# A change to a kernel

A Trainium2 kernel in raw Bass. Each change is traced through the code before it is run; then its result is given, and at the end why.

## The inputs

From the reference program:

~~~python
D_MODEL = 1024
BATCH = 1
SEQ = 512
DEPTH = 1
MIX_WIDTH = D_MODEL
HEAD_DIM = 64
ATT_WIDTH = MIX_WIDTH // 2
ATT_HEADS = ATT_WIDTH // HEAD_DIM
IDX_HEADS = 4
IDX_DIM = HEAD_DIM
TOPK_MAX = 256
Q_BLOCK = 128
ROPE_THETA = 10000.0
INDEXER_SCALE = (IDX_HEADS ** -0.5) * (IDX_DIM ** -0.5)
SSD_WIDTH = MIX_WIDTH - ATT_WIDTH
SSD_HEAD_DIM = 64
SSD_HEADS = SSD_WIDTH // SSD_HEAD_DIM
SSD_GROUPS = 2
D_STATE = 64
CONV_WIDTH = 4
CONV_CH = SSD_WIDTH + 2 * SSD_GROUPS * D_STATE
CHUNK = 128
N_GROUPS_MOE = 4
EXPERTS_PER_GROUP = 4
N_EXPERTS = N_GROUPS_MOE * EXPERTS_PER_GROUP
TOP_K_IN_GROUP = 2
EXPERT_FF = 256
ALPHA = (2 * DEPTH) ** 0.25
BETA = (8 * DEPTH) ** -0.25
LN_EPS = 1e-5
IN_SPLIT_SIZES = (ATT_WIDTH, HEAD_DIM, HEAD_DIM, IDX_HEADS * IDX_DIM, IDX_DIM, IDX_HEADS, SSD_WIDTH, CONV_CH, SSD_HEADS)
IN_WIDTH = sum(IN_SPLIT_SIZES)
IN_SPLIT_POINTS = tuple(int(v) for v in np.cumsum(IN_SPLIT_SIZES)[:-1])
DEPTH_2 = 2
MEM_LEN = 256
RNN_WIDTH = D_MODEL
def setup_inputs(seed=0):
    out = dict(first_inputs(seed))
    for name, value in second_inputs(seed + 1).items():
        if name != "x":
            out[name + "_2"] = value
    return out
def setup_inputs(seed=0):
    import zlib
    import numpy as np
    out = dict(_drawn_inputs(seed))
    spreads = {}
    factors = {'conv_b': 5.777,
     'b_route_group': 18.599,
     'b_route_expert': 8.0,
     'conv_b_2': 6.6,
     'b_rg_2': 200.0,
     'b_ig_2': 64.0,
     'sinks_2': 24.508}
    for name, (base, spread) in spreads.items():
        noise = np.random.default_rng([zlib.crc32(name.encode()), seed]).standard_normal(out[name].shape)
        drawn = base * np.exp(spread * noise) if base else spread * noise
        out[name] = jnp.asarray(drawn.astype(out[name].dtype))
    for name, factor in factors.items():
        out[name] = (out[name] * factor).astype(out[name].dtype)
    return out
~~~

## The kernel

This version passes the check below. Parts that the changes do not touch are left out, as marked.

~~~python
from contextlib import ExitStack
import numpy as np
import concourse.bass as bass
from concourse import mybir
ALU = mybir.AluOpType
ACT = mybir.ActivationFunctionType
F32 = mybir.dt.float32
F32R = mybir.dt.float32r
AX = mybir.AxisListType
P = 128
T = 512
NT = T // P
D = 1024
KD = D // P
HD = 64
# ... lines 16 to 18 left out
A_HEADS, I_HEADS, TOPK = 8, 4, 128
# ... lines 20 to 41 left out
PHASE_SEMS = ("params_landed", "act_link", "dve_link",
# ... lines 43 to 47 left out
              "scores", "scores_read", "maxima", "probs", "sink_exp", "probs_t", "probs_t_copied", "values", "values_read",
# ... lines 49 to 92 left out
def build(nc, A, out):
    KB = 1024
    top = [(nc.sbuf_base + 63) // 64 * 64]
    def place(name, shape, dtype=F32, offset=None):
        size = 4 * int(np.prod(shape[1:]))
        if offset is None:
            offset, top[0] = top[0], (top[0] + size + 63) // 64 * 64
        else:
            offset = arena + offset * KB
        return nc.alloc_sbuf_tensor_at(name, shape, dtype, offset=offset)
# ... lines 103 to 112 left out
    tap_bias = place("tap_bias", [P, KD])
    gate_bias = place("gate_bias", [P, 2, KD])
    lam = place("lam", [P, 8, KD])
    sink = place("sink", [P, Q_HEADS2])
    stats = place("stats", [P, NT, 2, 6])
# ... lines 118 to 127 stand in the diff
    short = place("short", [P, 1])
    sp = place("sp", [P, 8, 32])
    dt_raw = place("dt_raw", [P, 32])
    dt_a = place("dt_a", [P, 32])
    head_in = place("head_in", [P, 4, 8])
# ... lines 133 to 142 left out
    for name, width in CONSTS:
        consts[name] = const[:, at:at + width]
        at += width
    ident = consts["ident"]
    ps = nc.alloc_psum_tensor("ps", [P, 8, 512], F32)
# ... lines 148 to 150 left out
    sc1 = place("sc1", [P, 2, 2, T], F32, 46)
    pt1 = place("pt1", [P, 2, 2, T], F32, 54)
    ot1 = place("ot1", [P, NT, D], F32, 62)
    vt1 = place("vt1", [P, NT, HD], F32, 78)
# ... lines 155 to 178 left out
    sc2 = place("sc2", [P, 2, 2, 256], F32, 26)
    pt2 = place("pt2", [P, 2, 2, 256], F32, 30)
# ... lines 181 to 193 left out
    mt = place("mt", [P, 2, D], F32, 0)
# ... lines 195 to 208 left out
    UNITS1 = [(i, p) for i in range(NT) for p in range(A_HEADS // 2)]
    UNITS2 = [(i, p) for i in range(NT) for p in range(Q_HEADS2 // 2)]
    UNITS3 = [(i, p) for i in range(NT) for p in range(X_HEADS // 2)]
    def width1(unit):
        return (unit[0] + 1) * P
    def width2(unit):
# ... lines 215 to 220 stand in the diff
        s = {name: sem(name) for name in PHASE_SEMS}
        nums = sorted(v.num for v in s.values())
        assert nums == list(range(nums[0], nums[0] + len(nums)))
        phase_range = range(nums[0], nums[-1] + 1)
        raw_landed = [sem(f"raw_landed{i}") for i in range(RING)]
# ... lines 226 to 241 left out
        def f_pair(v, c0, width=256):
            for h in range(2):
                yield v[:, 4 * h:4 * h + 4, c0:c0 + width]
# ... lines 245 to 247 left out
        def slabs_first():
            w = view(A["w_in"][0])
# ... lines 250 to 256 left out
            yield from rows(view(A["w_out"][0]), range(KD))
            yield view(A["w_route"][0])
        def expert_up(e):
            for w in (A["w_gate"], A["w_up"]):
                yield from f_pair(view(w[0][e]), 0)
        def expert_down(e):
            v = view(A["w_down"][0][e])
            for h in range(2):
                yield v[:, :, 512 * h:512 * h + 512]
        def layer_slabs(l):
            w = view(A["w_in_2"][l])
            for c0 in [*range(QQ0, KK0, 256), KK0]:
                yield from f_pair(w, c0)
            for p in range(4):
                yield from f_pair(w, GATT0 + 256 * p)
                yield from f_pair(view(A["w_br_attn_2"][l]), 256 * p)
            for p in range(4):
                yield from f_pair(w, XR0 + 256 * p)
            for name in ("w_rg_2", "w_ig_2"):
                v = A[name][l].rearrange("b (k p) n -> p (b k) n", p=P)
# ... lines 277 to 280 left out
            for p in range(4):
                yield from f_pair(w, GRNN0 + 256 * p)
                yield from f_pair(view(A["w_br_rnn_2"][l]), 256 * p)
            yield from rows(view(A["w_out_2"][l]), range(KD))
            for p in range(4):
                yield from f_pair(view(A["ckv_w_2"][l]), 256 * p)
            yield from rows(view(A["ckv_w_2"][l]), range(KD), D)
            for p in range(4):
                yield from f_pair(view(A["cq_w_2"][l]), 256 * p)
            yield from rows(view(A["co_w_2"][l]), range(KD))
            wi, wo = view(A["ffn_wi_2"][l]), view(A["ffn_wo_2"][l])
# ... lines 292 to 297 left out
        def _(sync):
            slab = Count()
            def load(src):
                slot = slab.n % RING
                if slab.looped or slab.n >= RING:
                    sync.wait_ge(lo_done, slab.at(1 - RING))
                    if slab.looped:
                        sync.sem_inc(loads_begun, 1)
                k, n = src.shape[1], src.shape[2]
                sync.dma_start(w_raw[:, slot, :k * n].rearrange("p (k n) -> p k n", k=k), src)\
                    .then_inc(raw_landed[slot], 16)
                slab.n += 1
            for src in [*slabs_first(), *expert_up(0)]:
                load(src)
            assert slab.n == N_FIRST + 4
            with sync.Fori(0, EXPERTS - 1) as e:
                slab.enter(e * N_EXPERT)
                for src in [*expert_up(e + 1), *expert_down(e)]:
                    load(src)
            slab.leave()
            slab.n += (EXPERTS - 2) * N_EXPERT
            for src in expert_down(EXPERTS - 1):
                load(src)
            assert slab.n == L_BASE
            with sync.Fori(0, LAYERS) as l:
                slab.enter(l * N_LAYER)
                for src in layer_slabs(l):
                    load(src)
# ... lines 326 to 330 left out
        def _(pool):
            def low(slot, value):
                pool.wait_ge(hi_done, value)
                pool.tensor_tensor(w_lo[:, slot, :], w_raw[:, slot, :], w_hi[:, slot, :].bitcast(F32),
                                   ALU.subtract).then_inc(lo_done, 1)
# ... lines 336 to 341 left out
        def _(pe):
            slab, phase = Count(), Count()
            used_later = [False]
            def mm(o, a, b, first=True, last=True, inc=None):
                ins = pe.matmul(o, a, b, start=first, stop=last)
                if inc is not None:
                    assert not used_later[0]
                    ins.then_inc(s[inc], 1)
                elif used_later[0]:
                    ins.then_inc(slab_used, 1)
                    used_later[0] = False
                return ins
            def flip(o, a, inc=None):
                n = a.shape[0]
                ins = pe.transpose(o, a, ident[:n, :n])
                if inc is not None:
                    assert not used_later[0]
                    ins.then_inc(s[inc], 1)
                elif used_later[0]:
                    ins.then_inc(slab_used, 1)
                    used_later[0] = False
# ... lines 363 to 376 left out
            def three(o, ah, al, bh, bl, first, last, inc=None):
                mm(o, ah, bh, first, False)
                mm(o, al, bh, False, False)
                return mm(o, ah, bl, False, last, inc)
            def three_t(o, xh, xl, wh, wl, first, last, inc=None):
                mm(o, xh, wh, first, False)
                mm(o, xh, wl, False, False)
                return mm(o, xl, wh, False, last, inc)
            def pair_f(banks, xh, xl, width=256, nt=T, inc="products"):
                for h in range(2):
                    slot = take()
                    for c, m in enumerate((P, width - P)):
                        for kk in range(4):
                            k, col, end = 4 * h + kk, kk * width + c * P, kk == 3
# ... lines 391 to 408 left out
            def narrow_t(bank, width, step, inc):
                slot = take()
                for t in range(NT):
                    for k in range(KD):
                        tk, wk = slice(t * P, t * P + P), slice(k * width, k * width + width)
                        three_t(ps[:, bank, t * step:t * step + width], x_hi[:, k, tk], x_lo[:, k, tk],
# ... lines 415 to 417 left out
            def to_features(src, tiles=NT):
                for k in range(KD):
                    for t in range(tiles):
                        flip(ps[:, k, t * P:t * P + P], src[:, t, k * P:k * P + P],
                             "transposed" if t == tiles - 1 else None)
            def normed_to_features():
                flush()
                pe.wait_ge(s["summed"], NT)
                for t in range(NT):
                    pe.wait_ge(s["normalised"], t + 1)
# ... lines 428 to 459 stand in the diff
            for p in range(4):
                pair_f((2 * p, 2 * p + 1), x_hi, x_lo, 196 if p == 3 else 256)
            barrier()
            for j, c in enumerate((0, 1, 2, 3, 5, 6)):
                mm(ps[:, j, :], consts["rot1"], pf[:, c, :], inc="products")
            mm(ps[:, 6, :], consts["dup"], pf[:, 4, :], inc="products")
            mm(ps[:, 7, :], consts["duprot"], pf[:, 4, :], inc="products")
            pe.wait_ge(s["banks_read"], 1)
            mm(ps[:, 0, :], consts["dup"][:68, :], pf[:68, 7, :], inc="products")
            pe.wait_ge(s["banks_read"], 2)
            mm(ps[:, 1, :], consts["duprot"][:68, :], pf[:68, 7, :], inc="products")
            pe.wait_ge(s["banks_read"], 3)
            for t in range(NT):
                flip(ps[:, 2, t * P:t * P + P], pf[:, 4, t * P:t * P + P], "products" if t == NT - 1 else None)
            pe.wait_ge(s["banks_read"], 4)
            for t in range(NT):
                flip(ps[:, 3, t * P:t * P + 68], pf[:68, 7, t * P:t * P + P], "products" if t == NT - 1 else None)
            barrier()
            for i in range(1, NT):
                for h in range(I_HEADS):
# ... lines 480 to 482 left out
                    mm(ps[:, h, 0:(i + 1) * P], pf[b:b + HD, 5 + h // 2, i * P:i * P + P],
                       pf[b:b + HD, 7, 0:(i + 1) * P], inc="scores")
# ... lines 485 to 498 left out
            used_later[0] = True
            barrier()
            def scores1(u, unit):
                i, p = unit
                for h in range(2):
# ... lines 504 to 510 stand in the diff
                for t in range(NT):
                    flip(ps[:, c, t * P:t * P + P], xc1[:, c, t * P:t * P + P], "transposed" if t == NT - 1 else None)
            pe.wait_ge(s["sp_done"], 1)
            mm(ps[:, 5, 0:32], consts["tri"], dt_a[:, :])
            mm(ps[:, 6, 0:32], consts["one"], dt_a[:, :], inc="cumulated")
            barrier()
            for c in range(NT):
                tk = slice(c * P, c * P + P)
                for g in range(S_GROUPS):
# ... lines 520 to 523 left out
                    mm(ps[:, g, 0:P], xc1[r, 4, tk], xc1[r, 5, tk])
                    for h in range(4):
                        col = c * 8 + g * 4 + h
                        mm(ps[:, 2 + g, h * P:h * P + P], dt_a[:, col:col + 1].broadcast_to([P, P]), consts["tri"],
# ... lines 528 to 530 left out
                for g in range(S_GROUPS):
                    r = slice(HD * g, HD * g + HD)
                    mm(ps[:, 5 + 2 * g, 0:256], xc1[r, 5, tk], prev[r, :])
                    mm(ps[r, 6, 0:256], bt1[:, c, g * HD:g * HD + HD], xdec[:, c, g * 256:g * 256 + 256])
                for g in range(S_GROUPS):
                    pe.wait_ge(s["decayed"], 2 * c + g + 1)
                    for h in range(4):
                        q = (g * 4 + h) * HD
                        mm(ps[:, 4, q:q + HD], lm[:, g, h, :], xdt[:, c, q:q + HD],
                           inc="chunk_products" if (h == 3 and g == 1) else None)
            barrier()
            to_features(ot1)
# ... lines 543 to 579 left out
            with pe.Fori(0, LAYERS) as l:
# ... lines 581 to 589 left out
                for c in range(8):
                    mm(ps[:, c, :], consts["rot2"], qf[:, c, :], inc="products")
                pe.wait_ge(s["banks_read"], 1)
                mm(ps[:, 0, :], consts["rot2"], kr[:, :], inc="products")
                pe.wait_ge(s["banks_read"], 2)
                for t in range(NT):
                    flip(ps[:, 1, t * P:t * P + P], vr[:, t * P:t * P + P], "products" if t == NT - 1 else None)
                pe.wait_ge(s["turned"], 9)
                mm(ps[:, 2, :], consts["swap"], ks[:, 0, :], inc="products")
                barrier()
                def scores2(u, unit):
                    i, p = unit
                    lo, w = max(i - 1, 0) * P, width2(unit)
                    for h in range(2):
                        b = HD * h
                        mm(ps[:, 2 * (u % 2) + h, 0:w], qf[b:b + HD, p, i * P:i * P + P],
                           ks[b:b + HD, 0 if p // 4 == h else 1, lo:lo + w], inc="scores" if h == 1 else None)
                def values2(unit, h, j):
                    kv = HD * (unit[1] // 4)
                    return vt2[:, max(unit[0] - 1, 0) + j, kv:kv + HD]
                attention(UNITS2, width2, sc2, pt2, scores2, values2)
# ... lines 611 to 641 left out
                for p in range(4):
                    pair_f((2 * p, 2 * p + 1), x_hi, x_lo)
                barrier()
                gated(yh, yl)
                barrier()
# ... lines 647 to 653 stand in the diff
                    pair_f((2 * p, 2 * p + 1), mem_h, mem_l, nt=MEM)
                pe.wait_ge(s["evacuated"], 4)
                rows_t(mem_h, mem_l, KD, tiles=2)
                barrier()
                for p in range(4):
                    pair_f((2 * p, 2 * p + 1), x_hi, x_lo)
                barrier()
                def scores3(u, unit):
                    i, p = unit
                    for h in range(2):
                        for k in range(2):
                            c = 2 * (2 * p + h) + k
                            mm(ps[:, 2 * (u % 2) + h, 0:MEM], qc[:, c, i * P:i * P + P], kc[:, c, :],
                               k == 0, k == 1, "scores" if (h == 1 and k == 1) else None)
                def values3(unit, h, j):
                    head = 2 * unit[1] + h
                    return vc[:, j, 256 * head:256 * head + 256]
                attention(UNITS3, width3, sc3, pt3, scores3, values3)
# ... lines 672 to 693 left out
        def _(act):
            slab, phase = Count(), Count()
            links = [0]
            def link(ins):
                links[0] += 1
                ins.then_inc(s["act_link"], 1)
                act.wait_ge(s["act_link"], links[0])
# ... lines 701 to 706 left out
            def split(count, end=None):
                for _ in range(count):
# ... lines 709 to 714 left out
                    act.activation(w_hi[:, n % RING, :], w_raw[:, n % RING, :], ACT.Copy).then_inc(hi_done, 1)
                    slab.n += 1
            def load(*pairs):
                for dst, src in pairs:
                    act.dma_start(dst, src).then_inc(s["params_landed"], 16)
            def high_parts(hi, nt=T, affine=None):
                for k in range(KD):
                    act.wait_ge(s["transposed"], k + 1)
                    if affine is None:
                        act.activation(hi[:, k, 0:nt], ps[:, k, 0:nt], ACT.Copy).then_inc(s["hi_ready"], 1)
                        continue
                    g, b = affine(k)
                    if k >= 2:
# ... lines 728 to 755 stand in the diff
                act.wait_ge(s["sp_sum"], 1)
                act.activation(log, u, ACT.Ln).then_inc(s["sp_log"], 1)
            def per_feature(name, l):
                return A[name + "_f"][l]
            def load_norm(g, b, l):
                load((gain[:, 0, :], A[g][l].partition_broadcast(P)), (gain[:, 1, :], A[b][l].partition_broadcast(P)),
# ... lines 762 to 768 left out
            act.dma_start(const[:, :], A["tables"]).then_inc(start, 16)
            act.dma_start(res[:, :, :], A["x"][0].rearrange("(t p) d -> p t d", p=P)).then_inc(start, 16)
# ... lines 771 to 774 left out
            for j in range(8):
                m = 68 if j == 7 else P
                act.wait_ge(s["products"], j + 1)
                act.activation(pf[:m, j, :], ps[:m, j, :], ACT.Copy).then_inc(s["evacuated"], 1)
# ... lines 779 to 783 left out
            act.activation(vt1[:, :, :], tv[:, :, HD:2 * HD], ACT.Copy)
            act.wait_ge(s["products"], 12)
            tw = ps[:, 3, :].rearrange("p (t n) -> p t n", t=NT)
            act.activation(iw[:, :, :], tw[:, :, 64:68], ACT.Copy, scale=IDX_SCALE)
            barrier()
            for i in range(1, NT):
                w = (i + 1) * P
                for h in range(I_HEADS):
                    act.wait_ge(s["scores"], 4 * (i - 1) + h + 1)
# ... lines 793 to 795 left out
            for j in range(6):
                act.wait_ge(s["products"], j + 1)
                act.activation(pf[:, 8 + j, :], ps[:, j, :], ACT.Copy).then_inc(s["evacuated"], 1)
# ... lines 799 to 801 left out
            act.activation(dt_raw[:, :], ps[:, 6, 0:32], ACT.Copy)
# ... lines 803 to 805 left out
                act.activation(zt[:, t, :], ps[:, t, :], ACT.Silu)
            barrier()
            load((taps[:, :, 0:6], per_feature("conv_w", 0)),
                 (tap_bias[:, 0:6], per_feature("conv_b", 0)),
                 (head_in[:, 0, :], A["dt_bias"][0].partition_broadcast(P)),
# ... lines 811 to 817 stand in the diff
            for c in range(6):
                act.activation(xc1[:, c, :], pf[:, 8 + c, :], ACT.Identity, scale=taps[:, 3, c:c + 1],
                               bias=tap_bias[:, c:c + 1]).then_inc(s["taps0"], 1)
            act.activation(head_in[:, 3, :], head_in[:, 1, :], ACT.Exp).then_inc(s["gate_exp"], 1)
            softplus(sp[:, 2, :], sp[:, 1, :], sp[:, 4, :], sp[:, 3, :])
# ... lines 823 to 825 left out
            for c in range(4):
                act.wait_ge(s["transposed"], c + 1)
                act.activation(xt1[:, :, c * P:c * P + P], ps[:, c, :].rearrange("p (t n) -> p t n", t=NT),
                               ACT.Copy).then_inc(s["tokens_x"], 1)
            act.wait_ge(s["transposed"], 5)
            act.activation(bt1[:, :, :], ps[:, 4, :].rearrange("p (t n) -> p t n", t=NT), ACT.Copy)
            act.wait_ge(s["decay_in"], 1)
            act.activation(dec[:, 4, :], dec[:, 0, :], ACT.Exp).then_inc(s["decays"], 1)
            act.activation(dec[:, 5, :], dec[:, 3, :], ACT.Exp).then_inc(s["decays"], 1)
            act.activation(dec_t[:, :], dec[:, 2, :], ACT.Exp).then_inc(s["decays"], 1)
            barrier()
            for j in range(2 * NT):
                act.wait_ge(s["decay_masked"], j + 1)
                for h in range(4):
                    col = (j // 2) * 8 + (j % 2) * 4 + h
                    act.activation(lm[:, j % 2, h, :], lm[:, j % 2, h, :], ACT.Exp, bias=dec[:, 1, col:col + 1])\
# ... lines 842 to 848 left out
            load((route_b[:, :], A["b_route"][0].partition_broadcast(P)))
            split(7)
            deviations()
            act.wait_ge(s["params_landed"], 16 * 5)
# ... lines 853 to 855 left out
            act.activation(rt[:, :, 0:20], ps[:, 7, 0:P].rearrange("p (t n) -> p t n", t=NT)[:, :, 0:20], ACT.Copy)\
# ... lines 857 to 859 left out
            act.activation(rt[:, :, 24:28], rt[:, :, 24:28], ACT.Exp).then_inc(s["gate_exp"], 1)
            act.wait_ge(s["gate_in"], 2)
            act.activation(rt[:, :, 52:53], rt[:, :, 52:53], ACT.Exp).then_inc(s["gate_exp"], 1)
            def expert(e, after):
# ... lines 864 to 867 left out
                for c in range(2):
                    act.wait_ge(s["hidden"], 2 * e + (c + 1))
                    act.activation(eh[:, c, :], ehd[:, c, :], ACT.Copy).then_inc(s["hidden_hi"], 1)
# ... lines 871 to 881 left out
            act.wait_ge(s["params_landed"], 16 * 4)
            barrier()
            with act.Fori(0, LAYERS) as l:
                slab.enter(l * N_LAYER, l * (N_LAYER // RING))
                end = slab.n + N_LAYER
                load((taps[:, :, :], per_feature("conv_w_2", l)),
# ... lines 888 to 891 left out
                     (sink[:, :], A["sinks_2"][l].partition_broadcast(P)))
                split(RING)
                high_parts(x_hi)
                act.wait_ge(s["params_landed"], 16 * 6)
                barrier()
                for j in range(10):
                    act.wait_ge(s["products"], j + 1)
                    dst = qf[:, j, :] if j < 8 else (kr[:, :] if j == 8 else vr[:, :])
                    act.activation(dst, ps[:, j % 8, :], ACT.Copy).then_inc(s["evacuated"], 1)
                    if j % 2:
                        split(2)
                barrier()
                softplus(lam[:, 2, :], lam[:, 1, :], lam[:, 4, :], lam[:, 3, :])
                act.wait_ge(s["products"], 10)
                act.activation(vt2[:, :, :], ps[:, 1, :].rearrange("p (t n) -> p t n", t=NT), ACT.Copy)
# ... lines 907 to 913 stand in the diff
                def gates_of(p):
                    b = 4 * (p % 2)
                    for c in range(2):
                        act.wait_ge(s["products"], 4 * p + c + 1)
                        if p >= 1:
# ... lines 919 to 925 left out
                for j in range(8):
# ... lines 927 to 929 left out
                    link(act.activation(t4[:, j % 4, :], ps[:, j, :], ACT.Copy))
                    act.activation(xc2[:, j, :], t4[:, j % 4, :], ACT.Identity, scale=taps[:, 3, j:j + 1],
                                   bias=tap_bias[:, j:j + 1]).then_inc(s["taps0"], 1)
                    if j % 2:
                        split(2)
                        for i in ((j - 3, j - 2) if j >= 3 else ()):
                            act.wait_ge(s["convolved"], i + 1)
                            act.activation(yh[:, i, :], xc2[:, i, :], ACT.Copy).then_inc(s["hi_ready"], 1)
                for i in (6, 7):
                    act.wait_ge(s["convolved"], i + 1)
                    act.activation(yh[:, i, :], xc2[:, i, :], ACT.Copy).then_inc(s["hi_ready"], 1)
                barrier()
                for j in range(8):
                    act.wait_ge(s["products"], j + 1)
                    act.activation(ga[:, j, :], ps[:, j, :], ACT.Sigmoid, bias=gate_bias[:, 0, j:j + 1])\
# ... lines 945 to 947 left out
                for j in range(8):
# ... lines 949 to 951 left out
                    act.activation(vbuf[:, j % 2, :], ps[:, j, :], ACT.Sigmoid, bias=gate_bias[:, 1, j:j + 1])\
# ... lines 953 to 955 left out
                for j in range(8):
                    act.activation(t8[:, j, :], ga[:, j, :], ACT.Tanh, scale=lam[:, 6, j:j + 1])\
                       .then_inc(s["tanh_done"], 1)
                for j in range(8):
                    act.activation(ga[:, j, :], ga[:, j, :], ACT.Exp, scale=lam[:, 7, j:j + 1])\
# ... lines 961 to 965 left out
                for j in range(8):
# ... lines 967 to 970 left out
                    if j % 2:
                        split(2)
                        for i in (j - 1, j):
                            act.wait_ge(s["chunk_ready"], i + 1)
                            act.activation(yh[:, i, :], xc2[:, i, :], ACT.Copy).then_inc(s["hi_ready"], 1)
                barrier()
                for p in range(4):
                    gates_of(p)
                    for j in (2 * p, 2 * p + 1):
                        act.wait_ge(s["chunk_ready"], j + 1)
                        act.activation(mh[:, j, :], mg[:, j, :], ACT.Copy).then_inc(s["hi_ready"], 1)
# ... lines 982 to 993 stand in the diff
                    act.wait_ge(s["products"], j + 1)
                    act.activation(kc[:, j, :], ps[:, j, 0:MEM], ACT.Copy).then_inc(s["evacuated"], 1)
                    if j % 2:
                        split(2)
                split(8)
                for t in range(2):
                    act.wait_ge(s["products"], 8 + t + 1)
                    act.activation(vc[:, t, :].rearrange("p (h n) -> p h n", h=2), ps[:, 2 * t:2 * t + 2, :], ACT.Copy)
                barrier()
                for j in range(8):
                    act.wait_ge(s["products"], j + 1)
                    act.activation(qc[:, j, :], ps[:, j, :], ACT.Copy)
# ... lines 1006 to 1008 left out
                attention(UNITS3, width3, sc3, pt3)
# ... lines 1010 to 1015 left out
                act.wait_ge(s["params_landed"], 16 * 4)
                norm_high_parts()
                barrier()
                for half, (c0, n) in enumerate(FF_HALVES):
                    for p in range(n // 2):
# ... lines 1021 to 1027 left out
                        for c in range(2):
                            act.wait_ge(s["hidden"], 2 * p + c + 1)
                            act.activation(fh[:, 2 * p + c, :], fhd[:, c, :], ACT.Copy).then_inc(s["hidden_hi"], 1)
# ... lines 1031 to 1035 left out
                act.wait_ge(s["params_landed"], 16 * 4)
# ... lines 1037 to 1039 left out
        def _(dve):
            phase = Count()
            links = [0]
            def link(ins):
                links[0] += 1
                ins.then_inc(s["dve_link"], 1)
                dve.wait_ge(s["dve_link"], links[0])
# ... lines 1047 to 1055 left out
            def low_parts(hi, lo, source, nt=T, count=KD):
                for k in range(count):
                    dve.wait_ge(s["hi_ready"], k + 1)
                    dve.tensor_tensor(lo[:, k, 0:nt], source(k), hi[:, k, 0:nt].bitcast(F32), ALU.subtract)\
                       .then_inc(s["lo_ready"], 1)
            def from_banks(nt=T):
                return lambda k: ps[:, k, 0:nt]
            def from_vbuf(k):
                return vbuf[:, k % 2, :]
            def heads(v, n):
# ... lines 1066 to 1087 stand in the diff
                        dve.tensor_scalar(dst, src, scale, None, ALU.mult).then_inc(s["scores_read"], 1)
                    else:
                        dve.scalar_tensor_tensor(dst, src, scale, mask.unsqueeze(1).broadcast_to([P, 2, w]),
# ... lines 1091 to 1104 stand in the diff
                dve.tensor_tensor(mag, mag, x, ALU.max).then_inc(s["sp_in"], 1)
            def softplus_end(x, e, u, log, tmp, to):
                dve.wait_ge(s["sp_exp"], 1)
                dve.tensor_scalar(u, e, 1.0, None, ALU.add).then_inc(s["sp_sum"], 1)
                dve.wait_ge(s["sp_sum"], 1)
                link(dve.tensor_scalar(tmp, u, -1.0, None, ALU.add))
                link(dve.tensor_tensor(tmp, e, tmp, ALU.subtract))
                link(dve.reciprocal(to, u))
                link(dve.tensor_tensor(tmp, tmp, to, ALU.mult))
                dve.wait_ge(s["sp_log"], 1)
                link(dve.tensor_tensor(tmp, tmp, log, ALU.add))
                link(dve.tensor_scalar(to, x, 0.0, None, ALU.max))
                link(dve.tensor_tensor(to, to, tmp, ALU.add))
            def layer_norm(alpha, in_banks=True):
                def first(t):
                    if in_banks:
                        dve.wait_ge(s["products"], t + 1)
                        y = res[:, t, :].rearrange("p (a b) -> p a b", a=2)
                        dve.scalar_tensor_tensor(y, y, alpha, ps[:, 2 * t:2 * t + 2, :], ALU.mult, ALU.add)\
# ... lines 1124 to 1128 left out
                    dve.tensor_scalar(mv[:, t, 1:2], mv[:, t, 1:2], EPS, None, ALU.add).then_inc(s["variance"], 1)
                def second(t):
                    dve.wait_ge(s["deviation"], t + 1)
                    link(dve.reciprocal(rdev[:, t:t + 1], dev[:, t:t + 1]))
                    dve.tensor_scalar(res[:, t, :], res[:, t, :], mv[:, t, 0:1], rdev[:, t:t + 1],
                                      ALU.subtract, ALU.mult).then_inc(s["normalised"], 1)
# ... lines 1135 to 1139 left out
            def residual_gain(scale=None):
# ... lines 1141 to 1143 left out
                for t in range(NT):
                    ins = dve.tensor_tensor(res[:, t, :], res[:, t, :], gain[:, 1, :], ALU.add)
                link(ins)
                if scale is not None:
                    link(dve.tensor_scalar(res[:, :, :], res[:, :, :], scale, None, ALU.mult))
# ... lines 1149 to 1152 left out
            for j, c in enumerate((0, 1, 2, 3, 5, 6)):
# ... lines 1154 to 1157 left out
                link(dve.tensor_tensor(pf[:, c, :], rl[:, 0, :], rl[:, 1, :], ALU.add))
            for c, plain, turned, ready in ((4, 6, 7, 11), (7, 0, 1, 12)):
# ... lines 1160 to 1162 left out
                link(dve.tensor_tensor(pf[:, c, :], rl[:, 0, :], rl[:, 1, :], ALU.add))
            barrier()
            link(dve.memset(ones[:, :], 1.0))
            for i in range(1, NT):
                w = (i + 1) * P
                for h in range(I_HEADS):
# ... lines 1169 to 1173 left out
                    else:
                        dve.scalar_tensor_tensor(ix[:, i - 1, 0:w], rl[:, h, 0:w], iw[:, i, h:h + 1],
                                                 ix[:, i - 1, 0:w], ALU.mult, ALU.add).then_inc(s["relu_used"], 1)
                    dve.wait_ge(s["relu_used"], n)
                link(dve.tensor_tensor(ix[:, i - 1, w - P:w], ix[:, i - 1, w - P:w], consts["cmask"], ALU.add))
            link(dve.tensor_copy(mb[:, 0, 0:P], consts["cmask"]))
            for i in range(1, NT):
                w = (i + 1) * P
                sc, work, eq, pre = ix[:, i - 1, 0:w], ix[:, 3, 0:w], rl[:, 0, 0:w], rl[:, 1, 0:w]
                for r in range(TOPK // 8):
                    link(dve.max(top8[:, :], sc if r == 0 else work))
                    if r < TOPK // 8 - 1:
                        link(dve.match_replace(work, top8[:, :], sc if r == 0 else work, GONE))
                least = top8[:, 7:8]
                link(dve.tensor_scalar(mb[:, i, 0:w], sc, least, None, ALU.is_gt))
                link(dve.tensor_reduce(short[:, :], mb[:, i, 0:w], AX.X, ALU.add))
                link(dve.tensor_scalar(short[:, :], short[:, :], -1.0, float(TOPK), ALU.mult, ALU.add))
                link(dve.tensor_scalar(eq, sc, least, None, ALU.is_equal))
                link(dve.tensor_tensor_scan(pre, ones[:, 0:w], eq, 0.0, ALU.mult, ALU.add))
                link(dve.scalar_tensor_tensor(eq, pre, short[:, 0:1], eq, ALU.is_le, ALU.mult))
                link(dve.tensor_tensor(mb[:, i, 0:w], mb[:, i, 0:w], eq, ALU.add))
# ... lines 1195 to 1201 stand in the diff
                                   head_in[:, 0:1, :].broadcast_to([P, NT, 8]), ALU.add))
            softplus_start(x_sp, mag)
            for c in range(6):
                dve.wait_ge(s["taps0"], c + 1)
                for back in (1, 2, 3):
                    ins = dve.scalar_tensor_tensor(xc1[:, c, back:T], pf[:, 8 + c, 0:T - back], taps[:, 3 - back, c:c + 1],
                                                   xc1[:, c, back:T], ALU.mult, ALU.add)
# ... lines 1209 to 1220 left out
            dve.tensor_tensor(dec[:, 3, :], dec[:, 2, :], dec[:, 0, :], ALU.subtract).then_inc(s["decay_in"], 1)
            dve.wait_ge(s["tokens_x"], 4)
            x3, xdt3, xdec3 = (v[:, :, :].rearrange("p t (h n) -> p (t h) n", n=HD) for v in (xt1, xdt, xdec))
            link(dve.tensor_tensor(xdt3, x3, wide(dt, HD), ALU.mult))
            for t in range(NT):
                dve.tensor_tensor(heads(xsk[:, t, :], 8), heads(xt1[:, t, :], 8), wide(head_in[:, 2, :], HD), ALU.mult)
            dve.wait_ge(s["decays"], 3)
            dve.tensor_tensor(xdec3, xdt3, wide(dec[:, 5, :], HD), ALU.mult)
# ... lines 1229 to 1234 left out
            for c in range(NT):
                for g in range(S_GROUPS):
# ... lines 1237 to 1240 left out
                    dve.tensor_tensor(lm[:, g, :, :], heads(ps[:, 2 + g, :], 4),
                                      consts["cmask_t"].unsqueeze(1).broadcast_to([P, 4, P]), ALU.add)\
# ... lines 1243 to 1250 left out
                for g in range(S_GROUPS):
                    ins = dve.tensor_tensor(heads(yt[:, 256 * g:256 * g + 256], 4), heads(ps[:, 5 + 2 * g, 0:256], 4),
                                            wide(dec[:, 4, 8 * c + 4 * g:8 * c + 4 * g + 4], HD), ALU.mult)
                link(ins)
                link(dve.tensor_tensor(yt[:, :], yt[:, :], ps[:, 4, :], ALU.add))
                link(dve.tensor_tensor(heads(prev[:, :], 4), heads(prev[:, :], 4), wide(dec4[:, c, :], HD), ALU.mult))
                dve.tensor_tensor(prev[:, :], prev[:, :], ps[:, 6, 0:256], ALU.add).then_inc(s["state_ready"], 1)
                dve.wait_ge(s["state_ready"], c + 1)
                link(dve.tensor_tensor(yt[:, :], yt[:, :], xsk[:, c, :], ALU.add))
                link(dve.tensor_tensor(ot1[:, c, 512:D], yt[:, :], zt[:, c, :], ALU.mult))
                link(dve.scalar_tensor_tensor(sq[:, :], ot1[:, c, 512:D], 1.0, ot1[:, c, 512:D], ALU.mult, ALU.mult,
                                              accum_out=mv[:, c, 0:1]))
            dve.tensor_scalar(mv[:, :, 0], mv[:, :, 0], 1.0 / 512, EPS, ALU.mult, ALU.add).then_inc(s["variance"], 1)
            dve.wait_ge(s["deviation"], 1)
            link(dve.reciprocal(rdev[:, :], dev[:, :]))
            for c in range(NT):
                dve.tensor_scalar(ot1[:, c, 512:D], ot1[:, c, 512:D], rdev[:, c:c + 1], None, ALU.mult)
# ... lines 1268 to 1275 left out
            link(dve.tensor_tensor(rt[:, :, 0:20], rt[:, :, 0:20],
                                   route_b[:, :].unsqueeze(1).broadcast_to([P, NT, 20]), ALU.add))
            one4 = lambda v, n: v.broadcast_to([P, NT, n])
            def first_of_best(logits, best, onehot):
                link(dve.tensor_reduce(best, logits, AX.X, ALU.max))
                link(dve.tensor_tensor(onehot, logits, one4(best, 4), ALU.is_equal))
                link(dve.tensor_tensor(onehot, onehot, rank, ALU.mult))
                link(dve.tensor_reduce(rt[:, :, 63:64], onehot, AX.X, ALU.max))
# ... lines 1284 to 1289 left out
            dve.tensor_tensor(g_exp, g_log, one4(g_max, 4), ALU.subtract).then_inc(s["gate_in"], 1)
            e_log, e_tmp = rt[:, :, 32:36], rt[:, :, 36:40]
            link(dve.tensor_tensor(e_log, rt[:, :, 4:8], one4(rt[:, :, 28:29], 4), ALU.mult))
            for g in range(1, GROUPS):
                link(dve.tensor_tensor(e_tmp, rt[:, :, 4 + 4 * g:8 + 4 * g], one4(rt[:, :, 28 + g:29 + g], 4), ALU.mult))
                link(dve.tensor_tensor(e_log, e_log, e_tmp, ALU.add))
# ... lines 1296 to 1298 left out
            link(dve.tensor_tensor(e_tmp, e_tmp, e_log, ALU.add))
            first_of_best(e_tmp, m2, hot2)
            dve.tensor_tensor(e12, m2, m1, ALU.subtract).then_inc(s["gate_in"], 1)
            dve.wait_ge(s["gate_exp"], 2)
            gsum, w1, w2 = rt[:, :, 53:54], rt[:, :, 54:55], rt[:, :, 55:56]
            link(dve.tensor_reduce(gsum, g_exp, AX.X, ALU.add))
            link(dve.tensor_scalar(w1, e12, 1.0, None, ALU.add))
# ... lines 1306 to 1337 left out
            dve.wait_ge(s["params_landed"], 16 * 4)
# ... lines 1339 to 1341 left out
            with dve.Fori(0, LAYERS) as l:
# ... lines 1343 to 1350 left out
                for j in range(9):
                    raw, dst = (qf[:, j, :], qf[:, j, :]) if j < 8 else (kr[:, :], ks[:, 0, :])
# ... lines 1353 to 1357 left out
                    dve.tensor_tensor(dst, vbuf[:, 0, :], vbuf[:, 1, :], ALU.add).then_inc(s["turned"], 1)
# ... lines 1359 to 1412 left out
                for p in range(4):
                    b = 4 * (p % 2)
                    for c in range(2):
# ... lines 1416 to 1421 left out
                        dve.tensor_tensor(mg[:, j, :], mg[:, j, :], vbuf[:, c, :], ALU.add).then_inc(s["chunk_ready"], 1)
# ... lines 1423 to 1473 left out
                dve.wait_ge(s["params_landed"], 16 * 4)
# ... lines 1475 to 1504 left out
~~~

## The check

Each version is built for the chip and then run in the instruction-level simulator with its race detector on. The run must end, and the outputs must be finite and agree with the reference within bounds. A version can fail by a data race, a semaphore race, a deadlock, NaN or inf, wrong values, a read of memory that it has not written, or a refusal by the build. The simulator fills memory that was never written with NaN and refuses most reads of bytes that still belong to an earlier tile. The race detector takes semaphore waits and drains, with what follows from them, as order. Queue order serves between TensorE's matmuls and transposes, except in the row-tile case below; on another engine it does not order a compute instruction's write after an earlier compute instruction's read, whatever the distance. It also counts as data races, when nothing orders them, two engines on one PSUM bank and 32-partition quadrant, reads included; two matmuls from different row tiles of one tiling mode into one bank and quadrant; and two Pool instructions in which different Q7 cores both read or both write the same 16 partitions, the cores being counted from each operand's start partition. A wait on an engine's compute instruction covers its earlier compute instructions. Most reads of SBUF or PSUM bytes last written under another tensor's name are refused, padding included.

## Change 1, to the kernel above

~~~diff
--- before.py
+++ after.py
@@ -118,10 +118,10 @@
     mv = place("mv", [P, NT, 2])
     dev = place("dev", [P, NT])
     rdev = place("rdev", [P, NT])
-    nmax = place("nmax", [P, 2, 2])
-    den = place("den", [P, 2, 2])
-    esink = place("esink", [P, 2, 2])
-    rden = place("rden", [P, 2, 2])
+    nmax = place("nmax", [P, 4, 2])
+    den = place("den", [P, 4, 2])
+    esink = place("esink", [P, 4, 2])
+    rden = place("rden", [P, 4, 2])
     vbuf = place("vbuf", [P, 2, T])
     iw = place("iw", [P, NT, I_HEADS])
     top8 = place("top8", [P, 8])
@@ -215,6 +215,10 @@
         return 2 * P if unit[0] else P
     def width3(unit):
         return MEM
+    def transposed_bank(u, h, by_head):
+        return ps[:, 4 + h, :] if by_head else ps[:, 4 + u % 2, 256 * h:256 * h + 256]
+    def values_bank(u):
+        return ps[:, 6 + u % 2, :]
     with ExitStack() as ctx:
         def sem(name):
             return ctx.enter_context(nc.semaphore(name))
@@ -428,32 +432,43 @@
                     for k in range(KD):
                         flip(ps[:, k, t * P:t * P + P], res[:, t, k * P:k * P + P],
                              "transposed" if t == NT - 1 else None)
-            def attention(units, width, sc, pt, scores_of, values_of):
+            def attention(units, width, sc, pt, scores_of, values_of, by_head=False):
+                last = len(units) - 1
                 def scores(u):
+                    if u > last:
+                        return
                     if u >= 2:
                         pe.wait_ge(s["scores_read"], u - 1)
                     scores_of(u, units[u])
-                scores(0)
-                for u, unit in enumerate(units):
-                    n = width(unit) // P
-                    if u + 1 < len(units):
-                        scores(u + 1)
+                def transposes(u):
+                    n = width(units[u]) // P
                     pe.wait_ge(s["probs"], 2 * u + 2)
-                    if u >= 1:
-                        pe.wait_ge(s["probs_t_copied"], u)
                     for h in range(2):
+                        item = 2 * u + h if by_head else u
+                        if item >= 2 and (by_head or h == 0):
+                            pe.wait_ge(s["probs_t_copied"], item - 1)
                         for j in range(n):
-                            flip(ps[:, 4 + h, j * P:j * P + P], sc[:, u % 2, h, j * P:j * P + P],
-                                 "probs_t" if (h == 1 and j == n - 1) else None)
-                    pe.wait_ge(s["probs_t_copied"], u + 1)
+                            flip(transposed_bank(u, h, by_head)[:, j * P:j * P + P], sc[:, u % 2, h, j * P:j * P + P],
+                                 "probs_t" if (j == n - 1 and (by_head or h == 1)) else None)
+                def values(u):
+                    n = width(units[u]) // P
+                    pe.wait_ge(s["probs_t_copied"], 2 * (u + 1) if by_head else u + 1)
                     if u >= 2:
                         pe.wait_ge(s["values_read"], u - 1)
                     for h in range(2):
                         for j in range(n):
-                            v = values_of(unit, h, j)
+                            v = values_of(units[u], h, j)
                             dv = v.shape[-1]
-                            mm(ps[:, 6 + u % 2, h * dv:h * dv + dv], pt[:, u % 2, h, j * P:j * P + P], v,
+                            mm(values_bank(u)[:, h * dv:h * dv + dv], pt[:, u % 2, h, j * P:j * P + P], v,
                                j == 0, j == n - 1, "values" if (h == 1 and j == n - 1) else None)
+                scores(0)
+                scores(1)
+                for u in range(last + 1):
+                    transposes(u)
+                    scores(u + 2)
+                    if u >= 1:
+                        values(u - 1)
+                values(last)
             pe.wait_ge(start, 16 * 2)
             to_features(res)
             barrier()
@@ -504,7 +519,7 @@
                     b = HD * h
                     mm(ps[:, 2 * (u % 2) + h, 0:width1(unit)], pf[b:b + HD, p, i * P:i * P + P],
                        pf[b:b + HD, 4, 0:width1(unit)], inc="scores" if h == 1 else None)
-            attention(UNITS1, width1, sc1, pt1, scores1, lambda unit, h, j: vt1[:, j, :])
+            attention(UNITS1, width1, sc1, pt1, scores1, lambda unit, h, j: vt1[:, j, :], by_head=True)
             barrier()
             for c in range(5):
                 pe.wait_ge(s["activated"], c + 1)
@@ -647,7 +662,6 @@
                 rows_t(mh, ml, KD)
                 normed_to_features()
                 barrier()
-                pe.wait_ge(s["params_landed"], 16)
                 to_features(mt, tiles=2)
                 barrier()
                 for p in range(4):
@@ -728,28 +742,35 @@
                         act.wait_ge(s["lo_ready"], k - 1)
                     link(act.activation(vbuf[:, k % 2, 0:nt], ps[:, k, 0:nt], ACT.Identity, scale=g, bias=b))
                     act.activation(hi[:, k, 0:nt], vbuf[:, k % 2, 0:nt], ACT.Copy).then_inc(s["hi_ready"], 1)
-            def attention(units, width, sc, pt, sink_of=None):
+            def attention(units, width, sc, pt, sinks=False, by_head=False):
                 def exps(u):
                     w = width(units[u])
                     act.wait_ge(s["maxima"], u + 1)
+                    if u >= 4:
+                        act.wait_ge(s["values_read"], u - 3)
                     for h in range(2):
                         act.activation(sc[:, u % 2, h, 0:w], sc[:, u % 2, h, 0:w], ACT.Exp,
-                                       bias=nmax[:, u % 2, h:h + 1], accum_out=den[:, u % 2, h:h + 1])\
+                                       bias=nmax[:, u % 4, h:h + 1], accum_out=den[:, u % 4, h:h + 1])\
                            .then_inc(s["probs"], 1)
-                    if sink_of:
-                        for h in range(2):
-                            q = sink_of(units[u], h)
-                            act.activation(esink[:, u % 2, h:h + 1], sink[:, q:q + 1], ACT.Exp,
-                                           bias=nmax[:, u % 2, h:h + 1]).then_inc(s["sink_exp"], 1)
+                    if sinks:
+                        act.activation(esink[:, u % 4, :], esink[:, u % 4, :], ACT.Exp).then_inc(s["sink_exp"], 1)
                 exps(0)
                 for u, unit in enumerate(units):
                     if u + 1 < len(units):
                         exps(u + 1)
                     w = width(unit)
-                    act.wait_ge(s["probs_t"], u + 1)
                     if u >= 2:
                         act.wait_ge(s["values"], u - 1)
-                    act.activation(pt[:, u % 2, :, 0:w], ps[:, 4:6, 0:w], ACT.Copy).then_inc(s["probs_t_copied"], 1)
+                    if by_head:
+                        for h in range(2):
+                            act.wait_ge(s["probs_t"], 2 * u + h + 1)
+                            act.activation(pt[:, u % 2, h, 0:w], transposed_bank(u, h, True)[:, 0:w], ACT.Copy)\
+                               .then_inc(s["probs_t_copied"], 1)
+                    else:
+                        act.wait_ge(s["probs_t"], u + 1)
+                        src = ps[:, 4 + u % 2, :].rearrange("p (h n) -> p h n", h=2)
+                        act.activation(pt[:, u % 2, :, 0:w], src[:, :, 0:w], ACT.Copy)\
+                           .then_inc(s["probs_t_copied"], 1)
             def softplus(e, x, log, u):
                 act.wait_ge(s["sp_in"], 1)
                 act.activation(e, x, ACT.Exp, scale=-1.0).then_inc(s["sp_exp"], 1)
@@ -811,7 +832,7 @@
                  (head_in[:, 1, :], A["a_log"][0].partition_broadcast(P)),
                  (head_in[:, 2, :], A["d_skip"][0].partition_broadcast(P)),
                  (norm_w[:, :], per_feature("ssd_norm_w", 0)))
-            attention(UNITS1, width1, sc1, pt1)
+            attention(UNITS1, width1, sc1, pt1, by_head=True)
             act.wait_ge(s["params_landed"], 16 * 6)
             split(1)
             barrier()
@@ -907,7 +928,7 @@
                 act.wait_ge(s["products"], 11)
                 act.activation(ks[:, 1, :], ps[:, 2, :], ACT.Copy)
                 barrier()
-                attention(UNITS2, width2, sc2, pt2, lambda unit, h: 2 * unit[1] + h)
+                attention(UNITS2, width2, sc2, pt2, sinks=True)
                 barrier()
                 high_parts(oh2)
                 barrier()
@@ -982,12 +1003,12 @@
                     split(2)
                 barrier()
                 load_norm("ln1_g_2", "ln1_b_2", l)
+                load((mt[:, :, :], A["mem_2"][0].rearrange("(t p) d -> p t d", p=P)))
                 split(8)
                 deviations()
-                act.wait_ge(s["params_landed"], 16 * 4)
+                act.wait_ge(s["params_landed"], 16 * 5)
                 norm_high_parts()
                 barrier()
-                load((mt[:, :, :], A["mem_2"][0].rearrange("(t p) d -> p t d", p=P)))
                 high_parts(mem_h, nt=MEM)
                 barrier()
                 for j in range(8):
@@ -1066,22 +1087,13 @@
                 return v.rearrange("p (h n) -> p h n", h=n)
             def wide(v, n):
                 return v.unsqueeze(2).broadcast_to([v.shape[0], v.shape[1], n])
-            def attention(units, width, sc, mask_of, scale, out_of, sinks=None):
-                def finish(u):
-                    dst = out_of(units[u])
-                    dv = dst.shape[2]
-                    dve.wait_ge(s["values"], u + 1)
-                    if sinks:
-                        dve.wait_ge(s["sink_exp"], 2 * u + 2)
-                        link(dve.tensor_tensor(den[:, u % 2, :], den[:, u % 2, :], esink[:, u % 2, :], ALU.add))
-                    link(dve.reciprocal(rden[:, u % 2, :], den[:, u % 2, :]))
-                    dve.tensor_tensor(dst, heads(ps[:, 6 + u % 2, 0:2 * dv], 2), wide(rden[:, u % 2, :], dv), ALU.mult)\
-                       .then_inc(s["values_read"], 1)
-                for u, unit in enumerate(units):
-                    w = width(unit)
+            def attention(units, width, sc, mask_of, scale, out_of, sinks=None, by_head=False):
+                def front(u):
+                    unit = units[u]
+                    w, high = width(unit), nmax[:, u % 4, :]
                     dve.wait_ge(s["scores"], u + 1)
                     if u >= 2:
-                        dve.wait_ge(s["probs_t"], u - 1)
+                        dve.wait_ge(s["probs_t"], 2 * (u - 1) if by_head else u - 1)
                     dst, src = sc[:, u % 2, :, 0:w], ps[:, 2 * (u % 2):2 * (u % 2) + 2, 0:w]
                     mask = mask_of(unit)
                     if mask is None:
@@ -1091,14 +1103,27 @@
                                                  ALU.mult, ALU.add).then_inc(s["scores_read"], 1)
                     dve.wait_ge(s["scores_read"], u + 1)
                     if sinks:
-                        link(dve.tensor_reduce(nmax[:, u % 2, :], dst, AX.X, ALU.max))
-                        link(dve.tensor_tensor(nmax[:, u % 2, :], nmax[:, u % 2, :], sinks(unit), ALU.max))
-                        dve.tensor_scalar(nmax[:, u % 2, :], nmax[:, u % 2, :], -1.0, None, ALU.mult)\
-                           .then_inc(s["maxima"], 1)
+                        link(dve.tensor_reduce(high, dst, AX.X, ALU.max))
+                        link(dve.tensor_tensor(high, high, sinks(unit), ALU.max))
+                        dve.tensor_tensor(esink[:, u % 4, :], sinks(unit), high, ALU.subtract)
+                        dve.tensor_scalar(high, high, -1.0, None, ALU.mult).then_inc(s["maxima"], 1)
                     else:
-                        dve.tensor_reduce(nmax[:, u % 2, :], dst, AX.X, ALU.max, negate=True).then_inc(s["maxima"], 1)
-                    if u >= 1:
-                        finish(u - 1)
+                        dve.tensor_reduce(high, dst, AX.X, ALU.max, negate=True).then_inc(s["maxima"], 1)
+                def finish(u):
+                    dst, total = out_of(units[u]), den[:, u % 4, :]
+                    dv = dst.shape[2]
+                    dve.wait_ge(s["values"], u + 1)
+                    if sinks:
+                        dve.wait_ge(s["sink_exp"], u + 1)
+                        link(dve.tensor_tensor(total, total, esink[:, u % 4, :], ALU.add))
+                    link(dve.reciprocal(rden[:, u % 4, :], total))
+                    dve.tensor_tensor(dst, heads(values_bank(u)[:, 0:2 * dv], 2),
+                                      wide(rden[:, u % 4, :], dv), ALU.mult).then_inc(s["values_read"], 1)
+                for u in range(len(units)):
+                    front(u)
+                    if u >= 2:
+                        finish(u - 2)
+                finish(len(units) - 2)
                 finish(len(units) - 1)
             def softplus_start(x, mag):
                 link(dve.tensor_scalar(mag, x, -1.0, None, ALU.mult))
@@ -1195,7 +1220,7 @@
                 link(dve.tensor_scalar(mb[:, i, 0:w], mb[:, i, 0:w], -1.0, -NEG, ALU.add, ALU.mult))
             barrier()
             attention(UNITS1, width1, sc1, lambda unit: mb[:, unit[0], 0:width1(unit)], HD ** -0.5,
-                      lambda unit: heads(ot1[:, unit[0], P * unit[1]:P * unit[1] + P], 2))
+                      lambda unit: heads(ot1[:, unit[0], P * unit[1]:P * unit[1] + P], 2), by_head=True)
             barrier()
             x_sp, mag, e_sp, u_sp, l_sp, tmp, dt = (sp[:, i, :] for i in range(7))
             link(dve.tensor_tensor(x_sp.rearrange("p (t h) -> p t h", t=NT), dt_raw[:, :].rearrange("p (t h) -> p t h", t=NT),
~~~

### Trace

1. The hunks, in order.
- `nmax`, `den`, `esink`, `rden` grow from [P, 2, 2] to [P, 4, 2]; the slot index becomes `u % 4`.
- New helpers: `transposed_bank` (bank 4+h by head, else bank 4+u%2 at columns 256h) and `values_bank` (bank 6+u%2).
- PE `attention`: order becomes scores(0), scores(1), then transposes(u), scores(u+2), values(u-1). It touches `scores`, `scores_read`, `probs`, `probs_t`, `probs_t_copied`, `values`, `values_read`.
- PE UNITS1 call gets `by_head=True`.
- PE loses `pe.wait_ge(s["params_landed"], 16)` before `to_features(mt, tiles=2)`.
- ACT `attention`: new wait on `values_read`, one in-place Exp on `esink` per unit, copies to `pt` per head or per bank.
- ACT calls: `by_head=True` for UNITS1, `sinks=True` for UNITS2.
- The `mt` load moves one phase earlier; the `params_landed` wait goes from 16*4 to 16*5.
- DVE `attention`: `front(u)` and `finish(u - 2)`; a new subtract into `esink`; the `sink_exp` target becomes u+1.
- DVE UNITS1 call gets `by_head=True`.

2. Shapes and banks. The four tensors grow by 16 bytes each, and 32 bytes still round to one 64-byte step of `place`, so no address moves. By head, `width1` reaches 512, n = 4, which fills bank 4+h. Otherwise `width2` is 128 or 256 and MEM is 256 (`rows`/`to_features(mt, tiles=2)`), so each head fits its 256 columns. The ACT source `src[:, :, 0:w]` has shape [P, 2, w] and matches `pt[:, u % 2, :, 0:w]`. The subtract has two SBUF inputs, `sinks(unit)` and `high`, both [P, 2] from partition 0; it is legal on DVE.

3. Counts, by head (16 units). `probs_t` rises once per head, 32 in all. ACT waits for 2u+h+1: 1, 2, 3, up to 32. PE `values(u)` waits for `probs_t_copied` at 2(u+1): 2, 4, up to 32. DVE `front(2)` waits for `probs_t` 2, meaning both heads of unit 0 have left `sc` slot 0; `front(15)` waits for 28, which is unit 13 complete, slot 1. Bank 4+h reuse: item 2 waits for copy 1 (item 0, bank 4), item 3 for copy 2 (bank 5), item 31 for copy 30 (item 29, bank 5). Each wait names the last reader of the same bank.

4. Counts, not by head. `probs_t` and `probs_t_copied` rise once per unit. `transposes(2)` waits for copy 1, unit 0, bank 4. ACT reads bank 4+u%2 after `probs_t` u+1 while PE writes the other bank. `sink_exp` now rises once per unit and `finish(u)` waits for u+1: matched. UNITS3 uses `sinks` false on ACT by default.

5. Is there a cycle? PE: s0, s1, T0, s2, T1, s3, V0, T2, s4, V1. ACT: e0, e1, c0, e2, c1, e3, c2, e4, c3. DVE: f0, f1, f2, F0, f3, F1, f4, F2.
- T0 needs e0, which needs f0, which needs s0. s2 needs `scores_read` 1 from f0.
- c0 stands behind e1, which needs f1 and s1. T1 needs only e1.
- f2 needs s2 and T0. e2 needs f2. F0 needs V0, which needs c0, T1 and s3 (`scores_read` 2, from f1).
- T2 needs e2 and c0. c2 stands behind e3, which needs f3, behind F0, and waits for V0.
- e4 waits for `values_read` 1 (F0) and f4, which follows F1. F1 needs V1, which needs c1, T2 and s4 (f2).
- V2 waits for `values_read` 1 and c2.
- At the end, V15 needs c15 and F13; F14 and F15 follow.

Every wait points to an earlier item, so the run advances.

6. Slots of four. `den[u % 4]` is written by e(u); its last readers are in `finish(u-4)`, whose final multiply brings `values_read` to u-3. ACT waits for exactly that. `nmax[u % 4]` is rewritten by f(u); its reader e(u-4) precedes T(u-4), and f(u) waits for T(u-2). `esink[u % 4]` is rewritten in f(u) after `finish(u-4)` waited for `sink_exp` u-3 and linked its add. `rden[u % 4]` was read by the multiply of `finish(u-4)`; f(u-1) then waits on DVE's own `scores_read`, which covers that multiply. `pt` slot reuse is guarded by `values` u-1, and bank 6+u%2 by `values_read` u-1. These close.

7. The new subtract and its neighbours, in `front` with sinks (UNITS2, u = 0, `high = nmax[:, 0, :]`):
`link(dve.tensor_tensor(high, high, sinks(unit), ALU.max))`
`dve.tensor_tensor(esink[:, u % 4, :], sinks(unit), high, ALU.subtract)`
`dve.tensor_scalar(high, high, -1.0, None, ALU.mult).then_inc(s["maxima"], 1)`
The link orders the subtract's read after the max. The ACT read of `esink` waits for `maxima`, raised by the later DVE instruction, which covers the subtract. The value is sink minus max, so Exp gives the same quantity as before.

Does anything order the negation's write of `high` after the subtract's read of `high`? The subtract has no `link` and no `then_inc`. No wait and no drain stands between the two lines. Only queue order joins them, and the check states that on an engine other than TensorE queue order does not order a write after an earlier read. The old code had a linked max directly before the negation; the added line inserts an uncovered reader. This is a write after read on `nmax[:, 0, :]`, reached on the first unit of UNITS2 on every schedule.

8. The `mt` move. PE's removed wait is replaced by ACT's `act.wait_ge(s["params_landed"], 16 * 5)` before the phase's `barrier()`, and `to_features(mt, tiles=2)` comes after that barrier. The count: the passing code waited for 16*4 after `load_norm`, so four loads, plus `mt` makes five. The DMA now writes arena offset 0, 8 KB per partition, during `rows_t(mh, ml, KD)`. The placements of `mh` and `ml` are left out, so an overlap cannot be decided. This phase also lies after the second attention.

9. Weighing. Attention 1 runs without sinks and its waits close in steps 3, 5 and 6. The first fault met is in attention 2 of layer 0: the unlinked subtract reads `high`, and the next DVE instruction overwrites it. It is certain, since it depends on the absence of a wait and not on timing. The `mt` overlap is only possible and would come later. The forecast is a data race on `nmax`.

Verdict before the run: it fails with a data race (chance of passing: 4 in 100).

### Result

The version passed the check.

## Why change 1 passed

A near version failed with a data race:

~~~text
PsumBankConflict: PSUM bank conflict (core 0): PE WRITE(ps) and the earlier DVE READ(ps) both use PSUM bank 7, partitions 0-31, and nothing orders them: the earlier instruction is DVE instruction #174 and engine PE is only synchronized with DVE instructions through #172.
Prior Instruction I-11784 : DVE TensorTensor wait:S[dve_link]>=1 out=[dt.float32@ot1_91_set:[[4096, 128], [1, 128]]] in=[dt.float32@ps_set+3584:[[4096, 128], [1, 128]], dt.float32@rden_70_set:[[8, 128], [1, 2], [0, 64]]] op=AluOpType.mult  update:S[values_read]++1
[cut]
~~~

From that version to this one:

~~~diff
--- before.py
+++ after.py
@@ -217,7 +217,7 @@
         return MEM
     def transposed_bank(u, h, by_head):
-        return ps[:, 4 + (2 * u + h) % 3, :] if by_head else ps[:, 4 + u % 2, 256 * h:256 * h + 256]
-    def values_bank(u, by_head):
-        return ps[:, 7, 256 * (u % 2):256 * (u % 2) + 256] if by_head else ps[:, 6 + u % 2, :]
+        return ps[:, 4 + h, :] if by_head else ps[:, 4 + u % 2, 256 * h:256 * h + 256]
+    def values_bank(u):
+        return ps[:, 6 + u % 2, :]
     with ExitStack() as ctx:
         def sem(name):
@@ -446,7 +446,5 @@
                     for h in range(2):
                         item = 2 * u + h if by_head else u
-                        if by_head and item >= 3:
-                            pe.wait_ge(s["probs_t_copied"], item - 2)
-                        if not by_head and h == 0 and item >= 2:
+                        if item >= 2 and (by_head or h == 0):
                             pe.wait_ge(s["probs_t_copied"], item - 1)
                         for j in range(n):
@@ -462,5 +460,5 @@
                             v = values_of(units[u], h, j)
                             dv = v.shape[-1]
-                            mm(values_bank(u, by_head)[:, h * dv:h * dv + dv], pt[:, u % 2, h, j * P:j * P + P], v,
+                            mm(values_bank(u)[:, h * dv:h * dv + dv], pt[:, u % 2, h, j * P:j * P + P], v,
                                j == 0, j == n - 1, "values" if (h == 1 and j == n - 1) else None)
                 scores(0)
@@ -1120,5 +1118,5 @@
                         link(dve.tensor_tensor(total, total, esink[:, u % 4, :], ALU.add))
                     link(dve.reciprocal(rden[:, u % 4, :], total))
-                    dve.tensor_tensor(dst, heads(values_bank(u, by_head)[:, 0:2 * dv], 2),
+                    dve.tensor_tensor(dst, heads(values_bank(u)[:, 0:2 * dv], 2),
                                       wide(rden[:, u % 4, :], dv), ALU.mult).then_inc(s["values_read"], 1)
                 for u in range(len(units)):
~~~

The tightest place is the values bank. `values_bank(u)` returns `ps[:, 6 + u % 2, :]`, so consecutive units use different banks, and `pe.wait_ge(s["values_read"], u - 1)` names `finish(u - 2)`, the last reader of that bank: `values(2)` waits for 1, raised by the multiply of `finish(0)` on bank 6.

The near version placed both by-head slots in bank 7, at columns `256 * (u % 2)`. The same wait then covers only unit u-2, while DVE may still read unit u-1 from the other columns. The message shows this: a PE write and a DVE read on bank 7, partitions 0-31. The reader is I-11784, the multiply into `ot1` that raises `values_read`; its offset 3584 is 7 × 512, an even slot. Its `ot1` and `rden` operands carry no offset, so it is `finish(0)`. The writer is cut, but in that phase only `values` writes bank 7; `values(0)` is ordered before this read and `values(2)` waits for it, which leaves `values(1)`.

The rule stands in the check and in the Trainium skill, "PSUM — Partial Sum Buffer": two engines on one bank and quadrant collide even at disjoint columns.

The unlinked subtract before the negation of `high` drew no report. A simulator pass does not settle that pair on the chip (not run).

The trace in hindsight. Step 7 went wrong: "This is a write after read on `nmax[:, 0, :]`, reached on the first unit of UNITS2 on every schedule." Step 9 called it "certain". The lines were read correctly: no `link` follows the subtract. The assumption, taken from the check's wording on queue order, was that the detector reports this pair. The run passed with both lines in place, so that assumption did not hold for this pair, and no printed line says why. The Trainium skill, "VectorE: DVE Perf Modes", measures the same-engine hazard for read after write only and does not speak of a write after a read.

Step 2 cites `rows` for MEM = 256; the support is `MEM_LEN` and `tiles=2`. Step 6 closed bank 6+u%2, the real risk, correctly but in one clause. Step 5 says "T1 needs only e1" and "T2 needs e2 and c0", which holds only when `by_head` is false: by head, T1 waits for `probs_t_copied` 1 and 2 (c0) and T2 for 3 and 4 (c1), and these waits close no cycle either. The other counts of steps 3 to 6 and 8 recount correctly.

To carry over. When an attention pipeline is reordered and its PSUM slots are reassigned, check that each slot-reuse wait names the last reader of the whole bank, not only of the columns. An unlinked DVE read followed directly by an in-place DVE update of the same small tile passed in this run, so such a pair is a suspicion to weigh, not a certain failure.
